# A change to a kernel

A Trainium2 kernel in raw Bass. Each change is traced through the code before it is run; then its result is given, and at the end why.

## The inputs

From the reference program:

~~~python
D_MODEL = 1024
BATCH = 1
SEQ = 512
DEPTH = 2
N_A_LAYERS = DEPTH // 2
N_B_LAYERS = DEPTH - N_A_LAYERS
HEAD_DIM = 64
EPS = 1e-6
ROPE_THETA = 10000.0
MLSTM_HEADS = 4
MLSTM_DV = (3 * D_MODEL // 4) // MLSTM_HEADS
MLSTM_DQK = MLSTM_DV // 2
MLSTM_QK_W = MLSTM_HEADS * MLSTM_DQK
MLSTM_V_W = MLSTM_HEADS * MLSTM_DV
MLSTM_CHUNK = 64
GATE_SOFTCAP = 15.0
M_INIT = -1e30
SWA_Q_HEADS = (3 * D_MODEL // 4) // HEAD_DIM
SWA_KV_HEADS = 4
SWA_Q_W = SWA_Q_HEADS * HEAD_DIM
SWA_KV_W = SWA_KV_HEADS * HEAD_DIM
SWA_WINDOW = 128
MEM_TOKENS = 256
MEM_HEADS = 4
MEM_HEAD_DIM = (D_MODEL // 4) // MEM_HEADS
MEM_W = MEM_HEADS * MEM_HEAD_DIM
A_IN_W = 2 * MLSTM_QK_W + 2 * MLSTM_V_W + 2 * MLSTM_HEADS + MEM_W
B_IN_W = SWA_Q_W + MEM_W
MIX_W = MLSTM_V_W + MEM_W
D_FF = ((8 * D_MODEL // 3 + 255) // 256) * 256
CHUNK = 64
Q_BLOCK = 128
N_MIXERS = 2
HEAD_DIM_2 = 128
N_MEM = 256
MEM_WIDTH = MEM_HEADS * HEAD_DIM_2
MIX_WIDTH = 2 * D_MODEL
CONV_WIDTH = MIX_WIDTH - MEM_WIDTH
def setup_inputs(seed=0):
    out = dict(first_inputs(seed))
    for name, value in second_inputs(seed + 1).items():
        if name != "x":
            out[name + "_2"] = value
    return out
def setup_inputs(seed=0):
    import zlib
    import numpy as np
    out = dict(_drawn_inputs(seed))
    spreads = {}
    factors = {'sinks_b': 6.921,
     'mem_ln_g_2': 7.032,
     'mem_ln_b_2': 8.0,
     'a_conv_b_2': 8.0,
     'a_ln_g_2': 6.067,
     'a_ln_b_2': 8.0,
     'a_post_b_2': 3.908,
     'b_w_mkv_2': 4.938,
     'b_post_b_2': 5.681}
    for name, (base, spread) in spreads.items():
        noise = np.random.default_rng([zlib.crc32(name.encode()), seed]).standard_normal(out[name].shape)
        drawn = base * np.exp(spread * noise) if base else spread * noise
        out[name] = __import__('jax').numpy.asarray(drawn.astype(out[name].dtype))
    for name, factor in factors.items():
        out[name] = (out[name] * factor).astype(out[name].dtype)
    return out
~~~

## The kernel

This version passes the check below. Parts that the changes do not touch are left out, as marked.

~~~python
import math
import numpy as np
import concourse.bass as bass
from concourse import mybir
F32 = mybir.dt.float32
F32R = mybir.dt.float32r
I32 = mybir.dt.int32
ALU = mybir.AluOpType
AF = mybir.ActivationFunctionType
AX = mybir.AxisListType
P = 128
D = 1024
KB = D // P
SEQ = 512
NT = SEQ // P
MEMT = 2
MEM = MEMT * P
EPS = 1e-6
LN_EPS = 1e-5
NEG = -1e30
UNIT = 2048
LH, LQK, LV = 4, 96, 192
A_IN = 2 * LH * LQK + 2 * LH * LV + 2 * LH + 256
A_CHUNK = A_IN // 6
# ... lines 25 to 29 left out
SH, SKV, HD = 12, 4, 64
# ... lines 31 to 34 left out
AH = 12
IH, IHD = 8, 64
# ... lines 37 to 39 left out
GC_MEM, GC_LNG, GC_LNB = (0, 8), 16, 24
# ... lines 41 to 43 left out
GC_MIXPRE = GC_CB + 3 * CB, GC_CB + 3 * CB + 8
GC_FFNPRE = GC_CB + 3 * CB + 16, GC_CB + 3 * CB + 24
GC_KV = GC_CB + 3 * CB + 32
# ... lines 47 to 53 left out
K_ID, K_ONE = 0, 128
# ... lines 55 to 58 left out
N_CONST = K_SLOPE + AH
# ... lines 60 to 82 left out
A_SLOTS = [("a_glu", 0), ("a_glu", 1), ("a_glu", 2), ("a_glu", 10), ("a_glu", 3), ("a_mem_q", 0), ("a_glu", 4),
# ... lines 84 to 86 left out
def unit_order():
    def run(name, count):
        return [(*name, i) if isinstance(name, tuple) else (name, i) for i in range(count)]
    order = run("in_a", 4) + run(("mem_kv", 0), 2) + run(("mem_kv", 1), 2) + run("in_a", 12)[4:]
# ... lines 91 to 97 stand in the diff
U = {key: at for at, key in enumerate(ORDERED)}
N_UNITS = len(ORDERED)
# ... lines 100 to 109 left out
    def mark(self, *event, by=1):
        self.n += by
        if event:
            assert event not in self.table, event
            self.table[event] = self.name, self.n
        return self.sem, by
    def so_far(self):
        return self.name, self.n
# ... lines 118 to 120 left out
    def wait_ge(self, name, value):
        if value > self.covered.get(name, 0):
            self.covered[name] = value
            self.engine.wait_ge(self.tallies[name].sem, value)
# ... lines 125 to 131 left out
def build(nc, x_in, mem_in, mem2_in, pos_in, cols_in, rows_in, const_in, weights_in, out, known):
# ... lines 133 to 137 left out
    def after(*event):
        return known["events"][event] if known else ("loaded", 1)
# ... lines 140 to 146 left out
    T, A, V, G = tally("group_full"), tally("act_done"), tally("dve_done"), tally("pool_done")
    PE, ACT, DVE, POOL, SP = (Waits(e, tallies) for e in (pe, act, dve, pool, sp))
# ... lines 149 to 155 left out
    const = place("const", [P, N_CONST])
    cols = place("cols", [P, N_COLS])
    row_a = place("row_a", [P, D])
    row_b = place("row_b", [P, D])
    small = place("small", [P, 256])
    rotary = place("rotary", [P, 2, NT, 32])
    minus_half = small[:, 240:256]
    rms_eps, ln_eps = small[:, 224:228], small[:, 228:232]
    mix_squares, mix_root = small[:, 80:88], small[:, 88:92]
    x_root = small[:, 0:4]
    small_rows = place("small_rows", [P, 32])
    x_res = place("x_res", [P, NT, D])
# ... lines 168 to 188 left out
    xn = place("xn", [P, NT, D], offset=big + 45056)
    xn_first = place("xn_first", [P, NT, D], offset=big + 73728)
    mix_last = place("mix_last", [P, NT, 512], offset=big)
    mix_out = place("mix_out", [P, NT, 512], offset=big + 8192)
    mix_ffn = [[const[:, K_CAUS:K_CAUS + 512], place("mix_ffn0", [P, 512], offset=big + 94336)[:, :],
# ... lines 194 to 200 stand in the diff
    m2_parts = [place(f"m2_{part}", [P, KB, MEM], F32R, offset=o) for part, o in (("high", big + 16384), ("low", big + 77952))]
    scr2 = [place(f"scr2_{j}", [P, MEM], offset=big + 86144 + 1024 * j) for j in range(2)]
    m2_keys = place("m2_keys", [P, 1024], offset=big + 40960)
    m2_values = place("m2_values", [P, 1024], offset=big + 86144)
    mem_tok = [place("mem_tok0", [P, MEMT, D], offset=big + 57344), place("mem_tok1", [P, MEMT, D], offset=big + 77952)]
# ... lines 206 to 210 left out
    q_tok = place("q_tok", [P, NT, D], offset=big)
    kv_tok = place("kv_tok", [P, NT, 2 * SKV * HD], offset=big + 32768)
    kT = place("kT", [P, 2, SEQ], offset=big + 24576)
    kT_swapped = place("kT_swapped", [P, 2, SEQ], offset=big + 28672)
    qT = place("qT", [P, KB, SEQ], offset=big + 45184)
    Y = place("Y", [P, MIXB, SEQ], offset=big)
# ... lines 217 to 236 left out
    qiT = place("qiT", [P, 4, SEQ], offset=misc + 20480)
    wi = place("wi", [P, NT, IH], offset=misc + 28672)
# ... lines 239 to 241 left out
    kiT = place("kiT", [P, SEQ], offset=row_at)
    wiT = place("wiT", [P, SEQ], offset=row_at + 2048)
# ... lines 244 to 250 left out
    ident = const[:, K_ID:K_ID + P]
# ... lines 252 to 257 left out
    def take_bank(ring, *group):
        first, count = {"product": (0, 4), "spare": (4, 4), "all": (0, 8), "beside": (0, 2), "six": (2, 6), "five": (3, 5), "third": (2, 1), "fourth": (3, 1), "jobs": (6, 2), "sums": (7, 1)}[ring]
        b = first + turn.get(ring, 0) % count
        turn[ring] = turn.get(ring, 0) + 1
        if b in held:
            PE.wait_ge(*after("emptied", *held[b]))
        held[b] = group
        banks_of[group] = b
        return bank[b]
    def bank_of(*group):
        return bank[known["banks"][group] if known else 0]
    split, lowered, lowered_pool = [0], [0], [U[A_SLOTS[2]]]
# ... lines 270 to 278 left out
    def gained_blocks(u):
        matrix, *layer, i = ORDERED[u]
        n, base, first = {"mem_kv": (256, GC_MEM[layer[0] if layer else 0], 0), "in_a": (A_CHUNK, GC_MIXPRE[0], 4 * (i % 2)), "kv": (512, GC_KV, 4 * (i % 2)),
# ... lines 282 to 284 left out
    def split_act():
        u, j = split[0], split[0] % 2
        if u >= N_UNITS:
            return
        split[0] += 1
        ACT.wait_ge(*unit_there(u))
        ACT.wait_ge("unit_used", u - 1)
        blocks = gained_blocks(u)
        for q, (s, gain) in enumerate(blocks):
            act.activation(WH[j][:, s], RAW[j][:, s], AF.Copy, scale=gain).then_inc(
                *(hi.mark() if q == len(blocks) - 1 else A.mark("block", u, q)))
        if not blocks:
            act.activation(WH[j][:, :], RAW[j][:, :], AF.Copy).then_inc(*hi.mark())
# ... lines 298 to 302 left out
    def lower_dve(between=()):
        u, j = lowered[0], lowered[0] % 2
        if u >= N_UNITS:
            return
        lowered[0] += 1
        blocks = gained_blocks(u)
        for q, (s, gain) in enumerate(blocks):
            last = q == len(blocks) - 1
            if q == len(blocks) // 2:
                for then in between:
                    then()
            DVE.wait_ge(*(("split_hi", u + 1) if last else after("block", u, q)))
            dve.scalar_tensor_tensor(out=WL[j][:, s], in0=RAW[j][:, s], scalar=gain, in1=WH[j][:, s].bitcast(F32),
                                     op0=ALU.mult, op1=ALU.subtract).then_inc(*(lo.mark() if last else V.mark()))
        if blocks:
            return
        DVE.wait_ge("split_hi", u + 1)
        dve.tensor_tensor(WL[j][:, :], RAW[j][:, :], WH[j][:, :].bitcast(F32), ALU.subtract).then_inc(*lo.mark())
# ... lines 321 to 342 left out
        pe.matmul(ps, ah, bh, start=first, stop=False)
        pe.matmul(ps, ah, bl, start=False, stop=False)
        return pe.matmul(ps, al, bh, start=False, stop=last)
    FEATURE_STEPS = 18
    def feature_step_pe(k, u, n=SEQ, widths=(P, P), first=0, source=None, half=None,
                        ring="product"):
        xh, xl = source or (XH, XL)
        at = 0
        if half is not None:
            n, first, at = SEQ // 2, SEQ // 2 * half, SEQ // 2 * half
        if k == 0:
            PE.wait_ge("split_lo", u + 1)
        elif k <= 2 * KB:
            c, kb = divmod(k - 1, KB)
            w, j = widths[c], u % 2
            if kb == 0 and half != 1:
                take_bank(ring, u, c)
            ps = bank[banks_of[u, c]]
            s = slice(kb * 256 + sum(widths[:c]), kb * 256 + sum(widths[:c]) + w)
            mm = three_passes(ps[0:w, at:at + n], WH[j][:, s], WL[j][:, s], xh[:, kb, first:first + n],
                              xl[:, kb, first:first + n], kb == 0, kb == KB - 1)
            if kb == KB - 1 and half != 0:
                mm.then_inc(*(used if c else T).mark("full", u, c))
    def features_pe(u, **more):
        for k in range(FEATURE_STEPS):
            feature_step_pe(k, u, **more)
    def chunk_tile_pe(u, group, t, k0, n, k_blocks, tokens, per_unit=4, first=0, ring="product", last=False):
# ... lines 370 to 372 left out
        ps = bank[banks_of[(*group, t)]]
        for kb in ks:
# ... lines 375 to 379 left out
        if ks[-1] == k_blocks - 1:
            mm.then_inc(*(used if last else T).mark("full", *group, t))
        elif last:
            mm.then_inc(*used.mark())
    def chunk_unit_pe(u, group, k0, n, k_blocks, tiles, tokens, per_unit=4, first=0, ready=None, ring="product"):
        PE.wait_ge("split_lo", u + 1)
        if ready is not None:
            PE.wait_ge(*after(*ready, min(k0 + per_unit, k_blocks) - 1))
        for t in range(tiles):
            chunk_tile_pe(u, group, t, k0, n, k_blocks, tokens, per_unit, first, ring, t == tiles - 1)
    TAIL = [(0, 0), (1, 0), (0, 1), (1, 1), (2, 0), (3, 0), (2, 1), (3, 1)]
    def chunk_pe(u, group, n, k_blocks, tiles, tokens, per_unit=4, first=0, ready=None):
        for i, k0 in enumerate(range(0, k_blocks, per_unit)):
            chunk_unit_pe(u + i, group, k0, n, k_blocks, tiles, tokens, per_unit, first, ready)
    def from_x(kb):
        return XH, XL, kb
    def from_y(kb):
        return Y_high, Y_low, Y_ORDER[kb]
    def from_blocks(kb):
# ... lines 399 to 412 stand in the diff
                act.activation(ps, ps, AF.Square, scale=1.0 / 32, accum_out=sums(t)).then_inc(
                    *A.mark("emptied", *group, t))
        split_act()
    def chunk_out_dve(units=1):
        for _ in range(units):
            lower_dve()
    def first_loads_sp():
# ... lines 420 to 424 left out
        sp.dma_start(const[:, 0:K_BLOCK], const_in[:, 0:K_BLOCK]).then_inc(*loaded_first.mark(by=16))
        sp.dma_start(cols[:, GC_MIXPRE[0]:N_COLS], cols_in[:, GC_MIXPRE[0]:N_COLS]).then_inc(*loaded_first.mark("first", by=16))
# ... lines 427 to 429 left out
                load_x(j, pair)
        sp.dma_start(const[:, K_BLOCK:K_END_1], const_in[:, K_BLOCK:K_END_1]).then_inc(*loaded.mark(by=16))
        sp.dma_start(cols[:, 0:GC_MIXPRE[0]], cols_in[:, 0:GC_MIXPRE[0]]).then_inc(*loaded.mark(by=16))
        sp.dma_start(pos[:, :], pos_in).then_inc(*loaded.mark("constants", by=16))
    def first_loads_pool():
        pool.memset(minus_half, -0.5).then_inc(*G.mark())
        pool.memset(rms_eps, EPS).then_inc(*G.mark())
        pool.memset(ln_eps, LN_EPS).then_inc(*G.mark())
        POOL.wait_ge(*G.so_far())
        pool.dma_start(small_rows[:, 0:2 * LH + SH],
                       rows_in[R_GATE:N_ROWS].rearrange("(a n) -> a n", a=1).partition_broadcast(P)
                       ).then_inc(*pooled.mark("small_rows", by=16))
    def load_row_pool(which, start, name, n=D):
        dst, there = {"a": (row_a, in_row_a), "b": (row_b, in_row_b)}[which]
        src = rows_in[start:start + n].rearrange("(a n) -> a n", a=1).partition_broadcast(P)
        pool.dma_start(dst[:, 0:n], src).then_inc(*there.mark("row", name, by=16))
    def root_pool(v, eps, name):
        pool.tensor_tensor(v, v, eps[:, 0:v.shape[-1]] if known else eps, ALU.add).then_inc(*G.mark())
        POOL.wait_ge(*G.so_far())
        pool.tensor_tensor(v, v, minus_half[:, 0:v.shape[-1]] if known else v, ALU.pow).then_inc(*G.mark("root", *name))
    def inverse_root_dve(v, eps, name):
        dve.tensor_scalar(v, v, eps, None, ALU.add).then_inc(*V.mark("spread", *name))
        DVE.wait_ge(*after("root", *name))
    def inverse_root_pool(v, name):
        POOL.wait_ge(*after("spread", *name))
        pool.tensor_tensor(v, v, minus_half[:, 0:v.shape[-1]] if known else v, ALU.pow).then_inc(*G.mark("root", *name))
    def squares_of(name):
        return xn_first if name == ("n0",) else xn
    def turn_tile_pe(name, src, t, ring="spare", halves=range(2)):
        for half in halves:
            ps = take_bank(ring, *name, t, half)
            for q in range(4):
                kb = 4 * half + q
                mm = pe.transpose(ps[:, q * P:(q + 1) * P], src[:, t, kb * P:(kb + 1) * P], ident)
            mm.then_inc(*T.mark("full", *name, t, half))
    def parts_of_tile_act(name, t, high=None, halves=range(2)):
        high = XH if high is None else high
        for half in halves:
# ... lines 468 to 473 left out
        for half in halves:
# ... lines 475 to 496 left out
    def updated_dve(name, t, mixes):
        DVE.wait_ge(*after("root", "mix", *name, t))
        for c in range(2):
            x = x_res[:, t, 512 * c:512 * c + 512]
            dve.scalar_tensor_tensor(out=x, in0=mixes[c](t), scalar=mix_root[:, t:t + 1], in1=x, op0=ALU.mult,
                                     op1=ALU.add).then_inc(*(V.mark("updated", *name, t) if c else V.mark()))
    def x_sum_dve(name, t):
        DVE.wait_ge(*after("squared", *name, t))
        dve.tensor_scalar(x_root[:, t:t + 1], x_root[:, t:t + 1], EPS, None, ALU.add).then_inc(*V.mark("x_sum", *name, t))
    def power_pool(v, event, name):
        POOL.wait_ge(*after(*event))
        pool.tensor_tensor(v, v, minus_half[:, 0:1], ALU.pow).then_inc(*G.mark("root", *name))
    def tail_pe(name, group, u, k0, k_blocks, tokens, pre):
        for t, b in TAIL:
            if t == 0:
                PE.wait_ge("split_lo", u + b + 1)
            if (t, b) == (3, 1):
                turn_normed_pe(name, 0, pre)
# ... lines 515 to 530 stand in the diff
            feature_step_pe(k, u, half=0)
        if not pre:
            turn_normed_pe(name, 2, pre)
        for k in range(FEATURE_STEPS):
            if k == KB // 2 + 1 and pre:
                turn_normed_pe(name, 2, pre)
            if k == (KB + KB // 2 if pre else KB):
# ... lines 538 to 543 left out
    def tail_act(name, group, pre, rooted=False):
# ... lines 545 to 559 left out
        for t in range(2, NT if rooted else 2):
            squares_act(name, t, True)
    def tail_dve(name, group, mixes, pre, rooted=False):
        for t in range(2):
            mix_scaled_dve(group, 1, t, last_mix)
            mix_sum_dve(name, t)
        for t in range(2):
# ... lines 567 to 573 stand in the diff
            mix_sum_dve(name, 2 + t)
        for t in range(2, NT):
# ... lines 576 to 582 stand in the diff
            x_sum_dve(name, t)
    def tail_pool(name, pre, rooted=False):
        for first in range(0, NT, 2):
            for t in range(first, first + 2):
                power_pool(mix_root[:, t:t + 1], ("mix_sum", *name, t), ("mix", *name, t))
            for t in range(first, first + 2 if pre else first):
                power_pool(x_root[:, t:t + 1], ("x_sum", *name, t), ("x", *name, t))
        for t in range(NT if rooted else 0):
            power_pool(x_root[:, t:t + 1], ("x_sum", *name, t), ("x", *name, t))
    def norm_pool(name):
        for t in range(NT):
            POOL.wait_ge(*after("squared", *name, t))
            root_pool(x_root[:, t:t + 1], rms_eps, ("x", *name, t))
    def squares_act(name, t, update):
        if update:
# ... lines 598 to 606 stand in the diff
        PE.wait_ge(*after("m1_scaled"))
        for pair in range(KB // 2):
            ps = take_bank("spare", "m1", pair)
            for q in range(2 * MEMT):
                half, t = divmod(q, MEMT)
                kb = 2 * pair + half
                mm = pe.transpose(ps[:, q * P:(q + 1) * P], mem_tok[0][:, t, kb * P:(kb + 1) * P], ident)
            mm.then_inc(*T.mark("full", "m1", pair))
# ... lines 615 to 618 left out
    def turn_memory_act():
        for pair in range(KB // 2):
            ACT.wait_ge(*after("full", "m1", pair))
            act.activation(memory_part(0, pair), memory_turned(pair), AF.Copy).then_inc(*A.mark("high", "m1", pair))
# ... lines 623 to 641 left out
        for kb in range(KB):
# ... lines 643 to 647 left out
        for kb in range(KB):
# ... lines 649 to 669 left out
        for layer in range(2):
            features_pe(M1 + 2 * layer, n=MEM, source=m1_parts)
            chunk_pe(M1 + 2 * layer + 1, ("mem_v", layer), 256, KB, MEMT, from_memory, per_unit=KB)
    def memory_squares_act():
        ACT.wait_ge(*after("mem"))
        act.activation(row_a[:, :], mem_tok[0][:, 1, :], AF.Square, scale=1.0 / 32, accum_out=m1_root[:, 1:2]).then_inc(
            *A.mark("m1_squared"))
    def memory_keys_act():
        for layer in range(2):
# ... lines 679 to 681 left out
    def memory_rows_dve():
        m1 = mem_tok[0]
        DVE.wait_ge(*after("mem"))
        dve.tensor_tensor_reduce(row_b[:, :], m1[:, 0, :], m1[:, 0, :], 1.0 / D, 0.0, ALU.mult, ALU.add,
# ... lines 686 to 688 left out
        inverse_root_dve(m1_root, EPS, ("m1",))
        for t in range(MEMT):
# ... lines 691 to 701 stand in the diff
    def memory_keys_pool():
        norm_pool(("n0",))
        inverse_root_pool(m1_root, ("m1",))
    def load_memory2_pool():
        POOL.wait_ge(*after("full", "ffn_out", 0, 1, NT - 1))
# ... lines 707 to 721 stand in the diff
        c2 = float(np.float32(two_pi - c1))
        c3 = float(two_pi - c1 - c2)
        magic = 12582912.0
        ang, turns, r = (angles[:, 128 * j:128 * j + 128] for j in range(3))
        pf = small[:, 8:12]
# ... lines 727 to 808 left out
    def in_a_tile_act(i, t):
        ACT.wait_ge(*after("full", "in_a", i, t))
        ACT.wait_ge(*after("root", "x", "n0", t))
# ... lines 812 to 817 stand in the diff
            parts_of_tile_act(("n0",), t, halves=[0])
        split_act()
# ... lines 820 to 852 left out
        for half in range(2):
# ... lines 854 to 906 left out
    def keys_turn_act(heads):
        for h in heads:
            ACT.wait_ge(*after("full", "qk", h))
            act.activation(qkT[0:LQK, h, :], bank_of("qk", h)[0:LQK, :], AF.Copy,
                           scale=1.0 if h < LH else LQK ** -0.5).then_inc(*A.mark("emptied", "qk", h))
    def log_sums_pe():
        PE.wait_ge(*after("log_forget"))
        ps = take_bank("spare", "log_sums")
# ... lines 915 to 926 left out
        act.activation(gates, gates, AF.Tanh, scale=1.0 / SOFTCAP).then_inc(*A.mark())
# ... lines 928 to 960 left out
    def S_of(i, w, layer=0):
        return (S_buf if layer else S_lstm)[i % 4][:, 0:w]
    def T_of(i, w, layer=0):
# ... lines 964 to 969 left out
        u, kb = U["in_a", 2 * LAST + b], 4 * b + q
# ... lines 971 to 975 left out
        mm = three_passes(bank[banks_of["in_a", LAST, t]][:, 0:A_CHUNK], XH[:, kb, tt], XL[:, kb, tt], WH[u % 2][:, s],
                          WL[u % 2][:, s], kb == 0, kb == KB - 1)
# ... lines 978 to 987 left out
        u, kb = U["out", 0, b], 4 * b + q
# ... lines 989 to 1050 left out
    def turn_scores_pe(name, S, w, ring="all"):
        ps = take_bank(ring, "turn", *name)
# ... lines 1053 to 1058 left out
    def mlstm_act():
        in_a_tile_act(LAST, 0)
        for n in range(max(max(TURN_STEPS), len(FIRST_ACT)) + 1):
            for stage, i in FIRST_ACT[n] if n < len(FIRST_ACT) else []:
# ... lines 1063 to 1075 left out
                else:
                    ACT.wait_ge(*after("full", "lstm_out", j))
                    ACT.wait_ge(*after("lstm_recip", j))
                    act.activation(mixed[:, t, h * LV:(h + 1) * LV], bank_of("lstm_out", j)[:, 0:LV], AF.Copy,
                                   scale=stat(4, i)).then_inc(*A.mark("emptied", "lstm_out", j))
# ... lines 1081 to 1146 left out
    def memory_job_act(stage, i, k, layer, turned_before=()):
# ... lines 1148 to 1201 left out
        for kb in range(KB):
# ... lines 1203 to 1207 left out
        for kb in range(KB):
# ... lines 1209 to 1211 left out
        for kb in range(KB):
# ... lines 1213 to 1217 left out
    def out_first_pe(layer, ready=()):
# ... lines 1219 to 1269 left out
        for _ in range(5):
# ... lines 1271 to 1273 left out
        for _ in range(5):
            split_act()
        tail_act(("n2", layer), ("ffn_out", layer, 1), False, layer == 0)
    def feed_forward_dve(layer):
# ... lines 1278 to 1283 left out
            dve.tensor_tensor(silu[i % 2], silu[i % 2], bank_of(u, 1)[:, :], ALU.mult).then_inc(*V.mark("emptied", u, 1))
# ... lines 1285 to 1288 left out
        for _ in range(5):
# ... lines 1290 to 1293 left out
        for _ in range(5):
            lower_dve()
        tail_dve(("n2", layer), ("ffn_out", layer, 1), (ffn_mix(layer), last_mix), False, layer == 0)
    def feed_forward_pool(layer):
        POOL.wait_ge(*after("emptied", "out", layer, 1, NT - 1))
        load_row_pool("a", R_FFNPOST[layer], f"ffn_post{layer}")
        tail_pool(("n2", layer), False, layer == 0)
    N2 = ("n2", 0)
    def kv_tile_pe(t, b):
        chunk_tile_pe(U["kv", b], ("kv",), t, 4 * b, 512, KB, from_x, last=t == NT - 1)
    def in_b_pe():
        PE.wait_ge("split_lo", U["kv", 0] + 1)
# ... lines 1306 to 1308 left out
        PE.wait_ge("split_lo", U["kv", 1] + 1)
# ... lines 1310 to 1312 left out
        for b in range(2):
            for t in range(2, NT):
# ... lines 1315 to 1325 stand in the diff
            for t in range(NT):
                mm = pe.transpose(ps[:, t * P:(t + 1) * P], src[:, t, c * P:(c + 1) * P], ident)
            mm.then_inc(*T.mark("full", name, c))
    def turn_all_act(name, blocks, dst):
        for c in blocks:
            ACT.wait_ge(*after("full", name, c))
            act.activation(dst[:, c, :], bank_of(name, c)[:, :], AF.Copy).then_inc(*A.mark("emptied", name, c))
    def in_b_act():
        for first in range(0, NT, 2):
            for t in range(first, first + 2):
                ACT.wait_ge(*after("full", "kv", t))
                ACT.wait_ge(*after("root", "x", *N2, t))
                act.activation(kv_tok[:, t, :], bank_of("kv", t)[:, :], AF.Copy, scale=x_root[:, t:t + 1]).then_inc(
# ... lines 1339 to 1354 stand in the diff
            for r in range(2):
                dve.tensor_copy(kT_swapped[64 * r:64 * r + 64, b, :],
                                kT[64 - 64 * r:128 - 64 * r, b, :]).then_inc(*V.mark("swapped", b, r))
        turn_memory2_dve()
# ... lines 1359 to 1368 stand in the diff
            sin = rotary[:, 1, t, :].rearrange("p (a f) -> p a f", a=1).to_broadcast([P, heads, 32])
            s1 = qT[:, scratch, 0:n].rearrange("p (h f) -> p h f", f=32)
            s2 = qT[:, scratch + 1, 0:n].rearrange("p (h f) -> p h f", f=32)
            dve.tensor_tensor(s1, x1, sin, ALU.mult).then_inc(*V.mark())
            dve.tensor_tensor(s2, x2, sin, ALU.mult).then_inc(*V.mark())
            DVE.wait_ge(*V.so_far())
            dve.tensor_tensor(x1, x1, cos, ALU.mult).then_inc(*V.mark())
            dve.tensor_tensor(x2, x2, cos, ALU.mult).then_inc(*V.mark())
            DVE.wait_ge(*V.so_far())
            dve.tensor_tensor(x1, x1, s2, ALU.subtract).then_inc(*V.mark())
            dve.tensor_tensor(x2, x2, s1, ALU.add).then_inc(*(V.mark("rotated", name) if t == NT - 1 else V.mark()))
            DVE.wait_ge(*V.so_far())
    SWA = [(t, h) for t in range(NT) for h in range(SH)]
    SLIDE_ORDER = staggered(16 + len(SWA), (0, 2, 3, 5))
    EARLY_BLOCKS, LATE_BLOCKS, LATE_STEP = (0, 1, 2, 3, 6, 7), (4, 5), 15
# ... lines 1384 to 1386 left out
    def band(t):
        return P if t == 0 else 2 * P
# ... lines 1389 to 1395 stand in the diff
                QUARTERS[e + 1 + 2 * q] = q
    BESIDE_LAGS = 2, 3
    BESIDE_ENTRIES = max(QUARTERS) + 1
# ... lines 1399 to 1404 left out
        layer, unit, k = BESIDE[e]
# ... lines 1406 to 1421 left out
    def beside_act(e):
# ... lines 1423 to 1426 left out
        layer, unit, k = BESIDE[e]
        u = U["mem2_kv", layer, unit]
        if unit < 2 and k in (KB, FEATURE_STEPS - 1):
# ... lines 1430 to 1433 left out
            act.activation(m2_keys[:, MEM * (2 * unit + c):MEM * (2 * unit + c + 1)], bank_of(u, c)[:, 0:MEM],
                           AF.Copy).then_inc(*A.mark("emptied", u, c))
        elif unit == 3 and k % KB == KB - 1:
# ... lines 1437 to 1440 left out
            act.activation(m2_values[:, 512 * t:512 * t + 512], bank_of("mem2_v", layer, t)[:, :], AF.Copy).then_inc(
                *A.mark("emptied", "mem2_v", layer, t))
    def beside_dve(e):
        if e in QUARTERS:
            lower_quarter_dve(QUARTERS[e])
    def park_pool():
        for layer in range(2):
            POOL.wait_ge(*after("emptied", U["mem2_kv", layer, 1], 1))
            pool.dma_start(mem_park[layer][:, 0:1024], m2_keys[:, :]).then_inc(*parked_keys.mark("park", layer, "keys", by=16))
# ... lines 1450 to 1457 stand in the diff
        PE.wait_ge(*after("emptied", "qT", EARLY_BLOCKS[-1]))
        PE.wait_ge(*after("swapped", 1, 1))
        PE.wait_ge(*after("low", "m2", KB - 1))
        for n, step in enumerate(SLIDE_PE):
            if n == LATE_STEP:
                PE.wait_ge(*after("rotated", ("q", 1)))
                turn_all_pe("qT", q_tok, LATE_BLOCKS, "six")
            other = beside(n)
            for stream, k in woven(len(step), len(other)):
# ... lines 1467 to 1478 left out
                elif stage == 3:
# ... lines 1480 to 1487 left out
                    mm.then_inc(*T.mark("full", "swa_out", i - 16))
    def slide_scores_pe(i):
# ... lines 1490 to 1496 left out
        if (t, h) == (0, 2 * LATE_BLOCKS[0]):
            PE.wait_ge(*after("emptied", "qT", LATE_BLOCKS[-1]))
        ps = take_bank("six", "swa", i - 16)
# ... lines 1500 to 1506 stand in the diff
            for stage, i in step:
# ... lines 1508 to 1564 left out
    def second_memory_job(layer, t, h, S_ring, T_ring, i):
        kv = kv2[layer]
        return dict(query=Y[:, AH + h, t * P:(t + 1) * P], keys=kv[:, h * MEM:(h + 1) * MEM], width=MEM,
                    value=lambda c: kv[:, 1024 + 512 * c + h * P:1024 + 512 * c + (h + 1) * P], S=S_ring[i % len(S_ring)],
                    T=T_ring[i % len(T_ring)], out=Y[:, AH + h, t * P:(t + 1) * P], bias=None, rings=(len(S_ring), len(T_ring)))
# ... lines 1570 to 1589 left out
        S = job["S"][:, 0:w]
# ... lines 1591 to 1613 left out
        S = job["S"][:, 0:w]
# ... lines 1615 to 1636 left out
            dve.scalar_tensor_tensor(out=job["S"][:, 0:job["width"]], in0=dist, scalar=slope, in1=chosen, op0=ALU.mult,
                                     op1=ALU.add).then_inc(*V.mark("bias", name, i))
# ... lines 1639 to 1767 left out
    def copy_features_act(u, dst, func=AF.Copy, widths=(P, P)):
# ... lines 1769 to 1801 left out
    def conv_act():
# ... lines 1803 to 1824 left out
        for step, now in enumerate(staggered(CB, (0, 2, 3))):
            for stage, i in now:
                if stage == 0:
                    c = Y_ORDER[i + 4]
                    ACT.wait_ge(*after("scaled_by_dev", c))
                    act.activation(Y[:, c, :], Y[:, c, :], AF.Silu, scale=col(GC_CG, c), bias=col(GC_CBETA, c)).then_inc(
# ... lines 1831 to 1833 left out
            if step in (5, 10):
                split_act()
        for _ in range(5):
            split_act()
# ... lines 1838 to 1844 stand in the diff
        u = U["a_glu", c]
        DVE.wait_ge(*after("emptied", u, 1))
        DVE.wait_ge(*after("full", u, 0))
        dve.tensor_tensor(conv_in[c][:, PAD:PAD + SEQ], glu_buffer(c), bank_of(u, 0)[:, :], ALU.mult).then_inc(*V.mark("emptied", u, 0))
    def tap_dve(c, k):
        so_far, source = bank[4 + c % 2][:, :], conv_in[c][:, k:k + SEQ]
# ... lines 1851 to 1881 left out
        lowered[0] = U["a_out", 0, 0]
# ... lines 1883 to 1917 left out
        for _ in range(3):
# ... lines 1919 to 1936 left out
    def conv_pool():
# ... lines 1938 to 1953 left out
        POOL.wait_ge("split_lo", U["b_index", 0])
# ... lines 1955 to 1958 left out
    def into_act(u, targets):
        for c, (dst, w) in enumerate(targets):
            ACT.wait_ge(*after("full", u, c))
            act.activation(dst, bank_of(u, c)[0:w, :], AF.Copy).then_inc(*A.mark("emptied", u, c))
        split_act()
    def index_pe():
        PE.wait_ge(*after("emptied", "ln_a", 1, 1))
        for k in range(FEATURE_STEPS):
            feature_step_pe(k, U["b_index", 0], widths=(IHD, IH), half=0)
        turn_ln_pe(2, "spare")
# ... lines 1969 to 2009 stand in the diff
    def index_step_pe(k, t):
        if k < IH and k % 2 == 0:
            w = (t + 1) * P
            for k in (k, k + 1):
                r = slice(IHD * (k % 2), IHD * (k % 2) + IHD)
                ps = take_bank("spare", "index", t, k)
                pe.matmul(ps[:, 0:w], qiT[r, k // 2, t * P:(t + 1) * P], kiT[r, 0:w], start=True, stop=True).then_inc(
                    *T.mark("full", "index", t, k))
    def index_step_act(k, t):
        if k < IH:
# ... lines 2020 to 2023 left out
            elif t > 1:
                ACT.wait_ge(*after("index_sum", t - 1, IH - 2 + k))
# ... lines 2026 to 2196 left out
        for _ in range(8):
# ... lines 2198 to 2212 left out
        for _ in range(3):
# ... lines 2214 to 2216 left out
        for _ in range(3):
            lower_dve()
        rows = "bpg", "bpb"
        for first in range(0, NT, 2):
# ... lines 2221 to 2276 left out
    def program_pool():
        first_loads_pool()
        memory_keys_pool()
        mlstm_pool()
        out_first_pool(0)
        feed_forward_pool(0)
        load_memory2_pool()
        sliding_pool()
        out_first_pool(1)
        feed_forward_pool(1)
        conv_pool()
        select_pool()
# ... lines 2289 to 2295 left out
def pack_weights(a):
    units = {}
# ... lines 2298 to 2301 left out
        units[key] = np.zeros((P, UNIT), np.float32)
# ... lines 2303 to 2323 left out
    def run(start, blocks):
        return [((start + 2 * P * i, P), (start + 2 * P * i + P, P)) for i in range(blocks // 2)]
    for layer in range(2):
        feature_blocks([("mem_kv", layer, 0)], a["w_mem_kv"][layer], run(0, 2))
        token_chunks([("mem_kv", layer, 1)], a["w_mem_kv"][layer][:, 256:], 256, per_unit=8)
    for layer, w in enumerate((a["a_w_mkv_2"][0], a["b_w_mkv_2"][0])):
# ... lines 2330 to 2335 left out
    for layer in range(2):
# ... lines 2337 to 2387 left out
~~~

## The check

Each version is built for the chip and then run in the instruction-level simulator with its race detector on. The run must end, and the outputs must be finite and agree with the reference within bounds. A version can fail by a data race, a semaphore race, a deadlock, NaN or inf, wrong values, a read of memory that it has not written, or a refusal by the build. The simulator fills memory that was never written with NaN and refuses most reads of bytes that still belong to an earlier tile. The race detector takes semaphore waits and drains, with what follows from them, as order. Queue order serves between TensorE's matmuls and transposes, except in the row-tile case below; on another engine it does not order a compute instruction's write after an earlier compute instruction's read, whatever the distance. It also counts as data races, when nothing orders them, two engines on one PSUM bank and 32-partition quadrant, reads included; two matmuls from different row tiles of one tiling mode into one bank and quadrant; and two Pool instructions in which different Q7 cores both read or both write the same 16 partitions, the cores being counted from each operand's start partition. A wait on an engine's compute instruction covers its earlier compute instructions. Most reads of SBUF or PSUM bytes last written under another tensor's name are refused, padding included.

## Change 1, to the kernel above

~~~diff
--- before.py
+++ after.py
@@ -91,7 +91,7 @@
     order += run(("out", 0), 4) + run(("ffn_in", 0), 22) + run(("ffn_out", 0), 12)
     order += run("kv", 2) + run("in_b", 4) + run(("mem2_kv", 0), 4) + run(("mem2_kv", 1), 4) + run(("out", 1), 4) + run(("ffn_in", 1), 22) + run(("ffn_out", 1), 12)
     order += A_SLOTS + [("a_out", c, i) for i in range(2) for c in range(2)] + [("a_out", c, i) for c in range(2) for i in (2, 3)]
-    order += run("b_index", 1) + run("b_index_q", 2) + run("b_key", 1) + run("b_mem_q", 2)
+    order += run("b_index", 1) + run("b_key", 1) + run("b_index_q", 2) + run("b_mem_q", 2)
     order += run("b_gate", 6) + run("b_q", 6) + [("b_gate", 6), ("b_gate", 7)]
     return order + run(("b_out", 0), 4) + run(("b_out", 1), 4)
 ORDERED = unit_order()
@@ -194,7 +194,6 @@
                 row_b[:, 0:512], row_b[:, 512:1024]],
                [place(f"mix_ffn1_{t}", [P, 512], offset=big + 2 * FB * SEQ * 4 + 2048 * t)[:, :] for t in range(2)]
                + [row_b[:, 0:512], row_b[:, 512:1024]]]
-    root_diag = [row_b[:, t * P:(t + 1) * P] for t in range(NT)]
     proj = place("proj", [P, NT, A_IN], offset=big)
     mem_kv1 = [place("mem_kv1_0", [P, 2, 2, 256], offset=big + 41088),
                place("mem_kv1_1", [P, 2, 2, 256], offset=big + 90240)]
@@ -399,14 +398,14 @@
         return Y_high, Y_low, kb
     def from_h(kb):
         return HH, HL, kb
-    def chunk_out_act(group, tiles, dst, sums=None, units=1, scale=lambda t: 1.0):
+    def chunk_out_act(group, tiles, dst, sums=None, units=1):
         for _ in range(units - 1):
             split_act()
         for t in range(tiles):
             ACT.wait_ge(*after("full", *group, t))
             ps = bank_of(*group, t)[:, 0:dst(t).shape[-1]] if known else bank[0]
             if sums is None:
-                act.activation(dst(t), ps, AF.Copy, scale=scale(t)).then_inc(*A.mark("emptied", *group, t))
+                act.activation(dst(t), ps, AF.Copy).then_inc(*A.mark("emptied", *group, t))
             else:
                 act.activation(dst(t), ps, AF.Copy).then_inc(*A.mark())
                 ACT.wait_ge(*A.so_far())
@@ -515,16 +514,8 @@
             chunk_tile_pe(u + b, group, t, k0 + 4 * b, 512, k_blocks, tokens, last=t == NT - 1)
         turn_normed_pe(name, 1, pre)
     def turn_normed_pe(name, t, pre):
-        PE.wait_ge(*after("root_diag" if pre else "updated", *name, t))
-        if not pre:
-            turn_tile_pe(name, x_res, t)
-            return
-        for half in range(2):
-            ps = take_bank("spare", *name, t, half)
-            for q in range(4):
-                kb = 4 * half + q
-                mm = pe.matmul(ps[:, q * P:(q + 1) * P], x_res[:, t, kb * P:(kb + 1) * P], root_diag[t], start=True, stop=True)
-            mm.then_inc(*T.mark("full", *name, t, half))
+        PE.wait_ge(*after("normed" if pre else "updated", *name, t))
+        turn_tile_pe(name, xn if pre else x_res, t)
     def head_pe(name, u, pre):
         PE.wait_ge(*after("emptied", *name, 1, 1))
         for k in range(FEATURE_STEPS):
@@ -567,7 +558,7 @@
             updated_dve(name, t, mixes)
         for t in range(2 if pre else 0):
             x_sum_dve(name, t)
-        lower_dve([lambda t=t: root_diag_dve(name, t) for t in range(2 if pre else 0)])
+        lower_dve([lambda t=t: normed_dve(name, t) for t in range(2 if pre else 0)])
         for t in range(2):
             parts_of_tile_dve(name, t)
             mix_scaled_dve(group, 1, 2 + t, last_mix)
@@ -576,7 +567,7 @@
             updated_dve(name, t, mixes)
         lower_dve([lambda t=t: x_sum_dve(name, t) for t in range(2, NT if pre else 2)])
         for t in range(2, NT if pre else 2):
-            root_diag_dve(name, t)
+            normed_dve(name, t)
         for t in range(2, NT):
             parts_of_tile_dve(name, t)
         for t in range(NT if rooted else 0):
@@ -598,9 +589,9 @@
             ACT.wait_ge(*after("updated", *name, t))
         act.activation(squares_of(name)[:, t, :], x_res[:, t, :], AF.Square, scale=1.0 / 32, accum_out=x_root[:, t:t + 1]).then_inc(
             *A.mark("squared", *name, t))
-    def root_diag_dve(name, t):
+    def normed_dve(name, t):
         DVE.wait_ge(*after("root", "x", *name, t))
-        dve.tensor_scalar(root_diag[t], ident, x_root[:, t:t + 1], None, ALU.mult).then_inc(*V.mark("root_diag", *name, t))
+        dve.tensor_scalar(xn[:, t, :], x_res[:, t, :], x_root[:, t:t + 1], None, ALU.mult).then_inc(*V.mark("normed", *name, t))
     def parts_there_pe(name):
         PE.wait_ge(*after("emptied", *name, NT - 1, 1))
     def turn_memory_pe():
@@ -691,11 +682,20 @@
             dve.tensor_scalar(m1[:, t, :], m1[:, t, :], m1_root[:, t:t + 1], None, ALU.mult).then_inc(
                 *(V.mark("m1_scaled") if t else V.mark()))
     m1_root = small[:, 12:12 + MEMT]
+    def memory2_stats_dve():
+        DVE.wait_ge(*after("mem2"))
+        for t in range(MEMT):
+            for c in range(2):
+                dve.bn_stats(small[:, 108 + 12 * t + 6 * c:114 + 12 * t + 6 * c],
+                             mem_tok[1][:, t, 512 * c:512 * c + 512]).then_inc(*V.mark())
+        DVE.wait_ge(*V.so_far())
+        for t in range(MEMT):
+            dve.bn_aggr(small[:, 100 + 2 * t:102 + 2 * t], small[:, 108 + 12 * t:120 + 12 * t]).then_inc(
+                *(V.mark("m2_spread") if t else V.mark()))
     def memory2_dve():
         m2 = mem_tok[1]
-        DVE.wait_ge(*after("mem2"))
+        DVE.wait_ge(*after("root", "m2"))
         for t in range(MEMT):
-            layer_norm_stats_dve(m2[:, t, :], t)
             dve.tensor_scalar(m2[:, t, :], m2[:, t, :], small[:, 100 + 2 * t:101 + 2 * t],
                               small[:, 101 + 2 * t:102 + 2 * t], ALU.subtract, ALU.mult).then_inc(
                 *(V.mark("m2_scaled") if t else V.mark()))
@@ -707,15 +707,8 @@
         pool.dma_start(mem_tok[1][:, :, :], mem2_in[0].rearrange("(t p) d -> p t d", p=P)).then_inc(
             *mem2_there.mark("mem2", by=16))
     def memory2_pool():
-        for t in range(MEMT):
-            inverse_root_pool(small[:, 101 + 2 * t:102 + 2 * t], ("m2", t))
-    def layer_norm_stats_dve(src, t):
-        for c in range(2):
-            dve.bn_stats(small[:, 108 + 12 * t + 6 * c:114 + 12 * t + 6 * c], src[:, 512 * c:512 * c + 512]).then_inc(*V.mark())
-        DVE.wait_ge(*V.so_far())
-        dve.bn_aggr(small[:, 100 + 2 * t:102 + 2 * t], small[:, 108 + 12 * t:120 + 12 * t]).then_inc(*V.mark())
-        DVE.wait_ge(*V.so_far())
-        inverse_root_dve(small[:, 101 + 2 * t:102 + 2 * t], LN_EPS, ("m2", t))
+        POOL.wait_ge(*after("m2_spread"))
+        root_pool(small[:, 100:104].rearrange("p (t s) -> p t s", s=2)[:, :, 1], ln_eps, ("m2",))
     def rotary_dve():
         two_pi = 2 * math.pi
         c1 = float(np.float32(6.28125))
@@ -812,6 +805,7 @@
         act.activation(proj[:, t, i * A_CHUNK:(i + 1) * A_CHUNK], bank_of("in_a", i, t)[:, 0:A_CHUNK], AF.Copy,
                        scale=x_root[:, t:t + 1]).then_inc(*A.mark("emptied", "in_a", i, t))
     def first_tiles_act():
+        act.activation(small[:, 92:93], small[:, 240:241], AF.Copy).then_inc(*A.mark())
         ACT.wait_ge(*after("first"))
         split_act()
         for t in range(NT):
@@ -1315,11 +1309,15 @@
                 PE.wait_ge(*after("emptied", *N2, t, 1))
                 kv_tile_pe(t, b)
         for c in range(2):
-            chunk_pe(U["in_b", 2 * c], ("q", c), 512, KB, NT, from_x)
+            chunk_unit_pe(U["in_b", 2 * c], ("q", c), 0, 512, KB, NT, from_x)
             if c == 0:
                 PE.wait_ge(*after("rotated", "k"))
                 turn_all_pe("kT", kv_tok, range(2))
                 turn_memory2_pe()
+            else:
+                PE.wait_ge(*after("rotated", ("q", 0)))
+                turn_all_pe("qT", q_tok, EARLY_BLOCKS[:4])
+            chunk_unit_pe(U["in_b", 2 * c + 1], ("q", c), 4, 512, KB, NT, from_x)
     def turn_all_pe(name, src, blocks, ring="spare"):
         for c in blocks:
             ps = take_bank(ring, name, c)
@@ -1339,16 +1337,25 @@
                     *A.mark("emptied", "kv", t))
             split_act()
         for c in range(2):
-            chunk_out_act(("q", c), NT, lambda t: q_tok[:, t, 512 * c:512 * c + 512], units=2,
-                          scale=lambda t: x_root[:, t:t + 1])
+            split_act()
             if c == 0:
                 turn_all_act("kT", range(2), kT)
                 turn_memory2_act()
+            else:
+                turn_all_act("qT", EARLY_BLOCKS[:4], qT)
+            for t in range(NT):
+                ACT.wait_ge(*after("full", "q", c, t))
+                act.activation(q_tok[:, t, 512 * c:512 * c + 512], bank_of("q", c, t)[:, :], AF.Copy,
+                               scale=x_root[:, t:t + 1]).then_inc(*A.mark("emptied", "q", c, t))
+            if c == 0:
+                split_act()
     def in_b_dve():
-        chunk_out_dve(units=2)
-        rotate_dve(kv_tok, SKV, ("kv",), 0, "k")
+        memory2_stats_dve()
+        for first in range(0, NT, 2):
+            lower_dve()
+            rotate_dve(kv_tok, SKV, ("kv",), 0, "k", range(first, first + 2))
         memory2_dve()
-        chunk_out_dve(units=2)
+        lower_dve()
         for b in range(2):
             DVE.wait_ge(*after("emptied", "kT", b))
         for b in range(2):
@@ -1359,10 +1366,9 @@
         rotate_dve(q_tok, KB, ("q", 0), 0, ("q", 0))
         chunk_out_dve(units=2)
     def rotate_dve(buf, heads, group, first, name, tiles=range(NT), scratch=0):
+        n = heads * 32
         for t in tiles:
             DVE.wait_ge(*after("emptied", *group, t))
-        n = heads * 32
-        for t in tiles:
             v4 = buf[:, t, first * HD:(first + heads) * HD].rearrange("p (h two f) -> p h two f", two=2, f=32)
             x1, x2 = v4[:, :, 0, :], v4[:, :, 1, :]
             cos = rotary[:, 0, t, :].rearrange("p (a f) -> p a f", a=1).to_broadcast([P, heads, 32])
@@ -1389,7 +1395,7 @@
     VALUE_STEPS = 2 * KB
     BESIDE = [(layer, unit, k) for layer in range(2) for unit in range(4)
               for k in range(FEATURE_STEPS if unit < 2 else VALUE_STEPS)]
-    QUARTERS = {}
+    QUARTERS = {1 + 2 * q: q for q in range(4)}
     for e, (layer, unit, k) in enumerate(BESIDE):
         if k == (FEATURE_STEPS if unit < 2 else VALUE_STEPS) - 1:
             for q in range(4):
@@ -1450,8 +1456,6 @@
             POOL.wait_ge(*after("emptied", "mem2_v", layer, MEMT - 1))
             pool.dma_start(mem_park[layer][:, 1024:2048], m2_values[:, :]).then_inc(*parked_values.mark("park", layer, "values", by=16))
     def sliding_pe():
-        PE.wait_ge(*after("rotated", ("q", 0)))
-        turn_all_pe("qT", q_tok, EARLY_BLOCKS[:4])
         for t in range(NT):
             PE.wait_ge(*after("emptied", "q", 1, t))
         turn_all_pe("qT", q_tok, EARLY_BLOCKS[4:])
@@ -1500,7 +1504,7 @@
         pe.matmul(ps[:, 0:w], qT[r, h // 2, t * P:(t + 1) * P], keys[r, g // 2, (t + 1) * P - w:(t + 1) * P],
                   start=True, stop=True).then_inc(*T.mark("full", "swa", i - 16))
     def sliding_act():
-        turn_all_act("qT", EARLY_BLOCKS, qT)
+        turn_all_act("qT", EARLY_BLOCKS[4:], qT)
         for n, step in enumerate(SLIDE_ORDER):
             if n == LATE_STEP:
                 turn_all_act("qT", LATE_BLOCKS, qT)
@@ -1838,7 +1842,7 @@
         for t in range(2):
             parts_of_tile_act(("ln_a",), t)
         split_act()
-        assert split[0] == U["b_index_q", 0] + 1
+        assert split[0] == U["b_key", 0] + 1
         for t in range(2, NT):
             parts_of_tile_act(("ln_a",), t)
     def a_glu_dve(c):
@@ -1969,41 +1973,45 @@
         for k in range(FEATURE_STEPS):
             if k == KB:
                 turn_ln_pe(3, "spare")
-            feature_step_pe(k, U["b_index_q", 0], half=0)
+            feature_step_pe(k, U["b_key", 0], half=0)
         PE.wait_ge(*after("emptied", "ln_a", NT - 1, 1))
         for k in range(FEATURE_STEPS):
             feature_step_pe(k, U["b_index", 0], widths=(IHD, IH), half=1)
         for k in range(FEATURE_STEPS):
-            feature_step_pe(k, U["b_index_q", 0], half=1)
-        features_pe(U["b_index_q", 1])
-        features_pe(U["b_key", 0])
+            feature_step_pe(k, U["b_key", 0], half=1)
+        features_pe(U["b_index_q", 0])
+        PE.wait_ge(*after("emptied", U["b_index", 0], 1))
+        ps = take_bank("spare", "wi")
+        for t in range(NT):
+            mm = pe.transpose(ps[:, t * IH:(t + 1) * IH], wiT[0:IH, t * P:(t + 1) * P], const[0:IH, K_ID:K_ID + IH])
+        mm.then_inc(*T.mark("full", "wi"))
         PE.wait_ge(*after("emptied", U["b_key", 0], 1))
         ps = take_bank("spare", "values")
         for t in range(NT):
             mm = pe.transpose(ps[:, t * P:(t + 1) * P], dvT[:, t * P:(t + 1) * P], ident)
         mm.then_inc(*T.mark("full", "values"))
-        ps = take_bank("spare", "wi")
-        for t in range(NT):
-            mm = pe.transpose(ps[:, t * IH:(t + 1) * IH], wiT[0:IH, t * P:(t + 1) * P], const[0:IH, K_ID:K_ID + IH])
-        mm.then_inc(*T.mark("full", "wi"))
+        features_pe(U["b_index_q", 1])
     def index_act():
         ACT.wait_ge(*after("normed", "a_out", NT - 1))
         into_act(U["b_index", 0], [(kiT[0:IHD, :], IHD), (wiT[0:IH, :], IH)])
-        for i in range(2):
-            into_act(U["b_index_q", i], [(qiT[:, 2 * i, :], P), (qiT[:, 2 * i + 1, :], P)])
         into_act(U["b_key", 0], [(dkT[:, :], P), (dvT[:, :], P)])
+        into_act(U["b_index_q", 0], [(qiT[:, 0, :], P), (qiT[:, 1, :], P)])
         ACT.wait_ge(*after("full", "values"))
         act.activation(d_val[:, :, :], bank_of("values")[:, :].rearrange("p (t d) -> p t d", t=NT), AF.Copy).then_inc(
             *A.mark("emptied", "values"))
+        into_act(U["b_index_q", 1], [(qiT[:, 2, :], P), (qiT[:, 3, :], P)])
     def index_dve():
-        lowered[0] = U["b_index_q", 1]
-        DVE.wait_ge("split_lo", U["b_index_q", 1])
-        for _ in range(4):
-            lower_dve()
+        lowered[0] = U["b_index_q", 0]
+        DVE.wait_ge("split_lo", U["b_index_q", 0])
+        lower_dve()
+        DVE.wait_ge(*after("emptied", U["b_index", 0], 0))
+        dve.tensor_copy(kiT[IHD:2 * IHD, :], kiT[0:IHD, :]).then_inc(*V.mark("ki_twice"))
+        lower_dve()
         DVE.wait_ge(*after("full", "wi"))
         dve.tensor_copy(wi[:, :, :], bank_of("wi")[:, 0:NT * IH].rearrange("p (t h) -> p t h", t=NT)).then_inc(
             *V.mark("emptied", "wi"))
-        dve.tensor_copy(kiT[IHD:2 * IHD, :], kiT[0:IHD, :]).then_inc(*V.mark("ki_twice"))
+        for _ in range(2):
+            lower_dve()
         DVE.wait_ge(*after("const2"))
         dve.tensor_copy(sel[:, 0, 0:P], const[:, K_ADM + 384:K_ADM + 512]).then_inc(*V.mark("sel", 0))
     INDEX_STEPS, SELECT_STEPS = IH + 1, TOPK // 8 + 1
~~~

### Trace

1. Hunks in order.
- `unit_order`: `b_key` moves ahead of `b_index_q`.
- `root_diag` (a view of `row_b`) is removed.
- `chunk_out_act` loses `scale`.
- `turn_normed_pe` transposes `xn` instead of multiplying `x_res` by a diagonal. `tail_dve` and `normed_dve` write `xn` and mark "normed".
- `memory2_stats_dve` is new, covering `small[:, 100:132]`. `memory2_dve` waits on ("root","m2"). `memory2_pool` uses `root_pool`.
- `first_tiles_act` gains a Copy from `small[:, 240:241]` to `small[:, 92:93]`.
- `in_b_pe/act/dve` and `rotate_dve`: the `qT` turn of blocks 0..3 moves into the second query half, and one lowering is deferred.
- `QUARTERS` gains entries 1, 3, 5, 7.
- `sliding_pe/act` lose the moved turn.
- `index_pe/act/dve` are reordered for `b_key`, "wi" and `kiT`.

2. Unit order. b_index is at index n, so b_key is n+1, b_index_q 0 is n+2 and b_index_q 1 is n+3. The count of four is unchanged. `assert split[0] == U["b_key", 0] + 1` is n+2, as before. `lowered[0] = U["b_index_q", 0]` is n+2, also as before. Packing goes by key.

3. `xn` as a DVE target. Could it collide with the squares that ACT writes there? `squares_act` writes `xn[:, t, :]` and marks "squared". `x_sum_dve` waits on that, `power_pool` waits on "x_sum", and `normed_dve` waits on ("root","x",…). The chain orders ACT's write before DVE's. PE waits on "normed" before the transpose. `xn` spans big+45056 to big+61440, bytes the squares already covered. Values: `x_res` times the root, then a transpose, equals the product with the diagonal. Some later writers of that region are in omitted lines, but feature work there follows the copies out of the transposed banks.

4. Memory statistics. Four `bn_stats` write 108..114, 114..120, 120..126 and 126..132. `DVE.wait_ge(*V.so_far())` stands before the two `bn_aggr`, which write 100..102 and 102..104. The last marks "m2_spread", and Pool waits for it. The strided view picks columns 101 and 103, shape [P,2], matching `ln_eps[:, 0:2]` and `minus_half[:, 0:2]`. `root_pool` waits on itself between add and power. All operands are SBUF, so Pool may use them. `DVE.wait_ge(*after("root", "m2"))` closes the loop.

5. The added ACT instruction. The line is `act.activation(small[:, 92:93], small[:, 240:241], AF.Copy)`, placed before `ACT.wait_ge(*after("first"))`.
- Column 240 belongs to `minus_half = small[:, 240:256]`.
- Its writer is `pool.memset(minus_half, -0.5).then_inc(*G.mark())`, the first instruction of `program_pool`, on another engine.
- Does some wait put the memset before this read? The new line has none in front of it in its function. The following wait is on "first", an SP DMA mark, and it comes after the read. `split_act` also comes later. An ACT wait on `G` would order the two, and none is printed ahead of it.
- The body of `program_act` is omitted, but `first_tiles_act` handles the first x tiles and waits there for the first load, so nothing printed puts an ACT wait on Pool in front.
- The Trainium skill's overview says the engines run their own streams and synchronize only through semaphores. The read and the memset are therefore unordered.
- On a schedule where ACT is earlier, the byte is also unwritten. The written value in column 92 goes to no printed reader; `mix_root` ends at 92.

6. Could Pool's memset being first help? It only makes the value likely to be there. The detector takes waits and drains as order, not timing. The suspicion stands as a data race on `small[:, 240:241]`.

7. `in_b` ordering, tested for a cycle.
- ACT: split in_b0 and in_b1 during the kv pairs; split in_b2 (needs in_b0 used); turn kT and memory; copy q0; split in_b3; split mem2 unit 0; turn qT 0..3; copy q1.
- DVE: lower in_b0, rotate kv 0..1, lower in_b1, rotate kv 2..3, `memory2_dve`, lower in_b2, low parts, rotate q0, two more lowers.
- PE: in_b0; wait rotated k; turn kT and memory; in_b1; in_b2; wait rotated q0; turn qT; in_b3.
- First trip: PE in_b0 needs DVE's first lower and the kv banks emptied. Middle: in_b2 needs q0 banks emptied, which ACT does before its c=1 split. Last: in_b3 needs the lower after rotate q0, whose split precedes it on ACT.
- No cycle appears, taking the kv units as already split when the stage starts.

8. Does the split count drop? The old code made 2+2+2 = 6 splits; the new makes 2+2+1 = 5. DVE goes from 6 to 5 lowers and regains one through `QUARTERS` 1, 3, 5, 7. Loop entries start at e=17, hence 18, so there is no collision. ACT's matching split is in omitted lines of `beside_act`, and nothing is decided there.

9. `qT` scratch. Rotating q0 uses `qT` blocks 0 and 1. PE turns only after ("rotated",("q",0)), whose wait covers the earlier DVE reads, so ACT's copies into blocks 0..3 follow.

10. Index part.
- PE: b_index, b_key, q0, wi, values, q1.
- Product banks go 0,1 / 2,3 / 0,1 / 2,3, each taken after its "emptied".
- ACT splits n+2 after b_index, n+3 after b_key, n+4 after q0, n+5 after q1. DVE lowers in that order, with the "wi" copy after the second.
- PE's q1 needs only the second lower, so nothing circles.
- The `kiT` copy now has `DVE.wait_ge(*after("emptied", U["b_index", 0], 0))`, which names its producer.

11. Ranking. The unordered ACT read of `minus_half` is met at the very start and does not depend on timing for a race detector. A never-written read of the same byte is the second possibility, if ACT really runs first. The other hunks close on printed waits. The forecast is a data race between ACT's Copy and Pool's memset on `small[:, 240:241]`, with the omitted start of `program_act` as the remaining doubt.

Verdict before the run: it fails with a data race (chance of passing: 12 in 100).

### Result

The version failed with a data race.

~~~text
RaceCondition: Single-core race (core 0)
READ(small_53) without proper synchronization with prior op WRITE(small_53) which is Pool instruction #5, but this READ is only synchronized with Pool instructions through #4.
Prior Instruction I-18384 :  PL Memset out=[dt.float32@small_53_set+240:[[256, 128], [1, 16]]] mode=Const constant=3204448256  update:S[pool_done]++1
Current Instruction I-10873 : ACT Activation out=[dt.float32@small_53_set+92:[[256, 128], [1, 1]]] in=[dt.float32@small_53_set+240:[[256, 128], [1, 1]], 0, 1, 0] func=ActivationFunctionType.Copy  update:S[act_done]++1
~~~

## Trying a fix

Step 5 names this fault: the Copy into `small` column 92 reads +240, while Pool instruction #5, the memset of +240, is uncovered, ACT being synchronized only through #4. The repair is to supply an ACT wait on the memset's own `pool_done` mark, keeping the early Copy.

~~~diff
--- before.py
+++ after.py
@@ -432,5 +432,5 @@
         sp.dma_start(pos[:, :], pos_in).then_inc(*loaded.mark("constants", by=16))
     def first_loads_pool():
-        pool.memset(minus_half, -0.5).then_inc(*G.mark())
+        pool.memset(minus_half, -0.5).then_inc(*G.mark("minus_half"))
         pool.memset(rms_eps, EPS).then_inc(*G.mark())
         pool.memset(ln_eps, LN_EPS).then_inc(*G.mark())
@@ -806,4 +806,5 @@
                        scale=x_root[:, t:t + 1]).then_inc(*A.mark("emptied", "in_a", i, t))
     def first_tiles_act():
+        ACT.wait_ge(*after("minus_half"))
         act.activation(small[:, 92:93], small[:, 240:241], AF.Copy).then_inc(*A.mark())
         ACT.wait_ge(*after("first"))
~~~

The memset is the first printed instruction of `first_loads_pool` and waits for nothing, so ACT's wait on its mark orders the write before the read and closes no cycle. No count changes, since the mark only gains a name. The remaining risk is a second fault hidden behind this early one: an omitted user of column 92, or an omitted index reader that relied on the old order of "wi", "ki_twice" and the query copies. A pass is the likelier outcome. Chance of passing: 82 in 100.

The patched version passed the check.

The run confirms that the named memset mark and ACT's wait on it close the reported race, with no second fault behind it; the patched version was not run on a chip. The patch cures the fault, since the wait orders the write before the read in the program itself. It gives up only ACT's freedom to issue the Copy before the memset has finished. The change's other hunks passed together, none tested alone.

## Why change 1 failed

The deciding rule is the check's own: semaphore waits and drains, with what follows from them, count as order between engines. The Trainium skill's overview agrees that the engines synchronize only through semaphores. Before the change the printed readers of `minus_half` were on Pool itself, behind the `POOL.wait_ge(*G.so_far())` in `first_loads_pool`.

On a chip (not run) the read could also come first and copy old bytes. The only result goes to column 92, just past `mix_root`, and no printed line reads that column. The race is genuine, but the outputs are likely unaffected.

The trace in hindsight. The forecast was right. Step 5 decided it, and step 6 rightly refused timing as order. These counts hold on a recount: `xn` from 45056 to 61440, 6 splits and 6 lowers against 5 and 5, and `QUARTERS` loop entries from 18.

Step 7's list leaves out `memory2_stats_dve`, which waits on "mem2" before the first lower. It also assumes that the kv units are already split. Step 8 leaves ACT's matching split to omitted lines, and step 10's bank numbers assume where the ring stands.

The result settles the doubt about the start of `program_act`: no wait there covers the memset. The patched version keeps all the other hunks, so together they pass the check.

To carry over. When a change adds an early instruction that reads a shared constant, even one whose result nothing uses, find the engine that writes the constant and check that a wait or drain ahead of the read covers that write. It may be a wait on the write itself, on a later compute instruction of the same engine if the write is a compute instruction's too, or on something that follows from such a wait. A wait that stands after the read does not order it.
